# A change to a kernel

A Trainium2 kernel in raw Bass. Each change is traced through the code before it is run; then its result is given, and at the end why.

## The inputs

From the reference program:

~~~python
D_MODEL = 1024
BATCH = 1
SEQ = 256
DEPTH = 2
MEM_LEN = 256
HEAD_DIM = 128
A_HEADS = 8
B_HEADS = 8
A_WIDTH = A_HEADS * HEAD_DIM
B_WIDTH = B_HEADS * HEAD_DIM
EVEN_WIDTH = A_WIDTH + B_WIDTH
EVEN_IN = 3 * A_WIDTH + 3 * B_WIDTH + EVEN_WIDTH
C_WIDTH = D_MODEL
C_BLOCKS = 8
C_BLOCK_DIM = C_WIDTH // C_BLOCKS
CONV_WIDTH = 4
RG_C = 8.0
D_HEADS = 8
D_WIDTH = D_HEADS * HEAD_DIM
ODD_WIDTH = C_WIDTH + D_WIDTH
ODD_IN = C_WIDTH + 3 * D_WIDTH + ODD_WIDTH
HGRN_CHUNK = 32
RET_CHUNK = 64
MOBA_BLOCK = 256
MOBA_TOPK = 3
MOBA_QCHUNK = 16
ROPE_THETA = 500000.0
ROPE_DIM = HEAD_DIM // 4
RET_THETA = 10000.0
XA_HEADS = 4
XA_HEAD_DIM = 128
XA_WIDTH = XA_HEADS * XA_HEAD_DIM
N_EVEN = (DEPTH + 1) // 2
N_ODD = DEPTH // 2
EPS = 1e-6
kernel_name = 'hybrid_hgrn2_moba_rglru_retention'
~~~

The reference program's inputs, by name, type and shape:

~~~text
x: float32 [1, 256, 1024]
mem: float32 [1, 256, 1024]
positions: int32 [1, 256]
hgrn_lb_logits: float32 [3, 1024]
ev_norm: float32 [1, 1024]
ev_w_in: float32 [1, 1024, 8192]
ev_hgrn_gain: float32 [1, 1024]
ev_w_out: float32 [1, 2048, 1024]
od_norm: float32 [1, 1024]
od_w_in: float32 [1, 1024, 6144]
od_conv_w: float32 [1, 4, 1024]
od_conv_b: float32 [1, 1024]
od_rg_wa: float32 [1, 8, 128, 128]
od_rg_ba: float32 [1, 1024]
od_rg_wx: float32 [1, 8, 128, 128]
od_rg_bx: float32 [1, 1024]
od_rg_lambda: float32 [1, 1024]
od_ret_gain: float32 [1, 1024]
od_ret_bias: float32 [1, 1024]
od_w_out: float32 [1, 2048, 1024]
xa_norm: float32 [2, 1024]
xa_mem_norm: float32 [2, 1024]
xa_wq: float32 [2, 1024, 512]
xa_wkv: float32 [2, 1024, 1024]
xa_wo: float32 [2, 512, 1024]
final_norm: float32 [1024]
~~~

## The kernel

This version passes the check below. Parts that the changes do not touch are left out, as marked.

~~~python
from contextlib import ExitStack
import numpy as np
import concourse.bass as bass
from concourse import mybir
F32 = mybir.dt.float32
F32R = mybir.dt.float32r
I32 = mybir.dt.int32
ALU = mybir.AluOpType
ACT = mybir.ActivationFunctionType
AX_X = mybir.AxisListType.X
P = 128
S = 256
D = 1024
KC = D // P
T = S // P
# ... lines 16 to 36 left out
SLABS = []
for _g in range(2):
    SLABS += [("A", "f", "F", _g), ("A", "i", "T", _g), ("A", "q", "F", _g), ("A", "z", "F", _g)]
for _g in range(2):
    SLABS += [("B", "q", "F", _g), ("B", "k", "F", _g), ("B", "v", "T", _g), ("B", "z", "F", _g)]
SLABS += [("OUT0", (0, 0), "T", 0), ("OUT0", (0, 1), "T", 0), ("OUT0", (1, 0), "T", 0), ("OUT0", (1, 1), "T", 0)]
SLABS += [("XA0", "k", "F", 0), ("XA0", "q", "F", 0), ("XA0", "v", "T", 0), ("XA0", "o", "W", 0), ("XA1", "k", "F", 0)]
for _g in range(2):
    SLABS += [("C", "x", "F", _g), ("C", "z", "F", _g)]
for _g in range(2):
    SLABS += [("D", "q", "F", _g), ("D", "k", "F", _g), ("D", "v", "T", _g), ("D", "z", "F", _g)]
SLABS += [("OUT1", (0, 0), "T", 0), ("OUT1", (0, 1), "T", 0), ("OUT1", (1, 0), "T", 0), ("OUT1", (1, 1), "T", 0)]
SLABS += [("XA1", "v", "T", 0), ("XA1", "q", "F", 0), ("XA1", "o", "W", 0)]
NSLAB = len(SLABS)
def slab(stage, part, g=0):
    return [n for n, s in enumerate(SLABS) if s[0] == stage and s[1] == part and s[3] == g][0]
TURN = {}
_t = 0
for _n, (_stage, _part, _kind, _g) in enumerate(SLABS):
    if _stage[:3] == "OUT" and _part[0] == 1:
        TURN[_n] = TURN[_n - 2]
# ... lines 58 to 63 stand in the diff
            return ctx.enter_context(nc.sbuf_tensor(name, shape, dt))
        def sem(name):
            return ctx.enter_context(nc.semaphore(name))
# ... lines 67 to 69 left out
        xT_hi = sb("xT_hi", [P, KC, S], F32R)
        xT_lo = sb("xT_lo", [P, KC, S], F32R)
        y_hi = sb("y_hi", [P, 2 * KC, S], F32R)
        y_lo = sb("y_lo", [P, 2 * KC, S], F32R)
        x_sb = sb("x_residual", [P, T, D])
        memT = sb("memT", [P, KC, S])
        W = sb("work", [P, 6, 1024])
        v_sb = sb("v_rows", [P, T, 512])
# ... lines 78 to 84 left out
        ident = sb("ident", [P, P])
# ... lines 86 to 99 left out
        st = sb("stats", [P, 64])
        def wview(i, n=1):
            return W[:, i:i + n, :].rearrange("p a b -> p (a b)")
        mem_rows = shared[:, :].rearrange("p (t d) -> p t d", t=T)
# ... lines 104 to 107 left out
        fgain = wview(1)
        kx = scan_mask[:, :].rearrange("p (h t) -> p h t", h=4)
        proj = [ctx.enter_context(nc.psum_tensor(f"proj{i}", [P, 512], F32)) for i in range(4)]
        head = [ctx.enter_context(nc.psum_tensor(f"head{i}", [P, 512], F32)) for i in range(4)]
        first_landed = [sem(f"first_landed{q}") for q in range(4)]
        w_landed = [sem(f"w_landed{i}") for i in range(2)]
# ... lines 114 to 119 stand in the diff
        mem_landed = sem("mem_landed")
        gain_landed = sem("gain_landed")
# ... lines 122 to 124 left out
        fgain_landed = sem("fgain_landed")
        out_landed = sem("out_landed")
# ... lines 127 to 140 left out
        row_normed = sem("row_normed")
        sumsq = sem("sumsq")
        inv_ready = sem("inv_ready")
        rstd_ready = sem("rstd_ready")
        normed = sem("normed")
        turned = sem("turned")
        memT_ready = sem("memT_ready")
        xT_hi_ready = sem("xT_hi_ready")
        xT_lo_ready = sem("xT_lo_ready")
        mn_hi_ready = sem("mn_hi_ready")
        mn_lo_ready = sem("mn_lo_ready")
        x_added = sem("x_added")
# ... lines 153 to 197 left out
        last_sumsq = sem("last_sumsq")
        last_root = sem("last_root")
# ... lines 200 to 205 stand in the diff
            return W[:, i, :].rearrange("p (h r c) -> p h r c", h=4, r=4)
        def param(name, k):
            c = PARAM_AT[name] + k
            return prm[:, c:c + 1]
        def dram_slab(n):
            stage, part, kind, g = SLABS[n]
# ... lines 212 to 230 left out
        def raw_quarter(n, q):
            kind = SLABS[n][2]
            r = raw[:, n % 2, :]
            if kind == "F":
                return r.rearrange("p (k c) -> p k c", k=KC)[:, :, P * q:P * q + P]
            if kind == "T":
# ... lines 237 to 239 left out
        def ring_quarter(ring, n, q):
            return ring[:, q, :].rearrange("p (k c) -> p k c", k=KC if SLABS[n][2] == "F" else 2)
        def bank(n, u, half=0):
            return proj[2 * ((TURN[n] + half) % 2) + u]
        def free_of(n, u, half=0):
# ... lines 245 to 250 stand in the diff
                return late_row.rearrange("p (h t) -> p h t", h=4)
            return blocks((4, 4, 3, 3, 2, None, 2, 2)[i])
        def conv_out(g):
            if g:
                return v_sb[:, :, :].rearrange("p t c -> p (t c)").rearrange("p (h t) -> p h t", h=4)
            return blocks(2)
        block = ctx.enter_context(nc.Block())
        @block.sync
        def _(sp):
            for t in range(T):
                sp.dma_start(x_sb[:, t, :], I["x"][0][P * t:P * t + P, :]).then_inc(x_landed[t], 16)
            def first_quarter(q):
                sp.dma_start(raw_quarter(0, q), dram_slab(0)[:, :, P * q:P * q + P]).then_inc(first_landed[q], 16)
            for q in range(4):
                first_quarter(q)
            for n in range(1, NSLAB):
                if n == 2:
                    sp.dma_start(const[:], I["shape_constants"]).then_inc(pos_landed, 16)
                    sp.dma_start(memT[:, 0, :].bitcast(I32), I["positions"].broadcast_to([P, S])).then_inc(pos_landed, 16)
                if n >= 2:
                    sp.wait_ge(lo_ready, 4 * (n - 1))
                if n == slab("B", "z", 0):
                    sp.dma_start(mem_rows, I["mem"][0].rearrange("(t p) d -> p t d", p=P)).then_inc(mem_landed, 16)
                if n == slab("C", "x", 0):
                    for m, name in enumerate(("od_rg_wa", "od_rg_wx")):
                        for g in range(2):
                            sp.dma_start(rg_w[:, 2 * g + m], I[name][0][4 * g:4 * g + 4].rearrange(
                                "h i j -> i h j")).then_inc(rg_landed[g], 16)
                sp.dma_start(raw[:, n % 2, :].rearrange("p (k c) -> p k c", k=4 if SLABS[n][2] == "W" else KC),
                             dram_slab(n)).then_inc(w_landed[n % 2], 16)
# ... lines 281 to 292 stand in the diff
            pool.memset(ident[:], 0.0)
            pool.drain()
            pool.affine_select(out=ident[:], in_=ident[:], compare_op=ALU.not_equal, fill=1.0, base=0,
# ... lines 296 to 298 left out
            for name, rows in PARAM_ROWS[1:]:
                src = I[name]
                src = (src.rearrange("(k p) -> k p", p=P) if len(src.shape) == 1 else
                       src.rearrange("a (k p) -> (a k) p", p=P) if len(src.shape) == 2 else
                       src.rearrange("a b (k p) -> (a b k) p", p=P))
                r = PARAM_AT[name]
                t = r // P
                pool.dma_start(prm_rows[r - P * t:r - P * t + rows, t, :], src).then_inc(prm_landed, 16)
# ... lines 307 to 360 left out
            rg_products(0)
            y_low(4)
# ... lines 363 to 368 stand in the diff
                n, q = divmod(4 * n + q + 3, 4)
                if n >= NSLAB:
                    return
                if n == 0:
                    act.wait_ge(first_landed[q], 16)
                elif q == 0:
                    act.wait_ge(w_landed[n % 2], 16 * ((n + 1) // 2))
                if n >= 1:
                    act.wait_ge(quarter_used, 4 * (n - 1) + q + 1)
                act.activation(ring_quarter(w_hi, n, q), raw_quarter(n, q), ACT.Copy).then_inc(hi_ready, 1)
            def square_half(i, src, c):
                if i > 1 and c == 0:
                    act.wait_ge(inv_ready, i - 1)
                for t in range(T):
                    act.drain()
                    last = act.activation(junk[:, 0:512], src[:, t, 512 * c:512 * c + 512], ACT.Square,
                                          accum_out=st[:, 2 * c + t:2 * c + t + 1])
                last.then_inc(sumsq, 1)
            def root(i):
                act.wait_ge(inv_ready, i)
                act.activation(st[:, 6:8], st[:, 4:6], ACT.Sqrt).then_inc(rstd_ready, 1)
            def xT_high(i, j0, gain, gk):
                for k in range(KC):
                    if k % 2 == 0:
                        act.wait_ge(turned, j0 + k // 2 + 1)
                    act.activation(xT_hi[:, k, :], head[k // 2][:, S * (k % 2):S * (k % 2) + S], ACT.Copy,
                                   scale=param(gain, gk + k)).then_inc(xT_hi_ready, 1)
            def mn_high(layer):
                for k in range(KC):
                    act.activation(y_hi[:, k, :], memT[:, k, :], ACT.Copy,
                                   scale=param("xa_mem_norm", KC * layer + k)).then_inc(mn_hi_ready, 1)
            def silu(n):
                i = {"A": 0, "B": 2, "C": 4, "D": 6}[SLABS[n][0]] + SLABS[n][3]
# ... lines 402 to 409 left out
            def copy_bank(n, u, dst, s):
                filled(act, n, u)
                act.activation(dst, bank(n, u)[:], ACT.Copy).then_inc(s, 1)
                act.drain().then_inc(free_of(n, u), 1)
            def v_rows(n):
                for t in range(T):
                    copy_bank(n, t, v_sb[:, t, :], v_ready)
            def y_high(i):
                G = i % 4
                act.wait_ge(y_ready, i + 1)
                act.activation(y_hi[:, 4 * G:4 * G + 4, :], y_src(i), ACT.Copy).then_inc(y_hi_ready, 1)
            def row_factor(t):
# ... lines 422 to 425 left out
                act.activation(st[:, 4 + t:5 + t], st[:, t:t + 1], ACT.Sqrt, scale=1.0 / D,
                               bias=st[:, 60:61]).then_inc(row_root, 1)
# ... lines 428 to 434 left out
            act.activation(prm[:, 0:KC], proj[2][:, 0:KC], ACT.Copy).then_inc(prm_ready, 1)
# ... lines 436 to 443 left out
            act.activation(prm[:, KC:], proj[2][:, KC:N_ROWS], ACT.Copy).then_inc(prm_ready, 1)
# ... lines 445 to 448 left out
            def squares_a(g):
                for u in range(2):
                    act.wait_ge(o_psum, 2 * g + u + 1)
                    act.activation(W[:, 5, 512 * u:512 * u + 512], head[u][:], ACT.Square).then_inc(o_square, 1)
# ... lines 453 to 458 left out
            def forget_gate(f, g, u):
                filled(act, f, u)
                act.activation(W[:, 0, 512 * u:512 * u + 512], bank(f, u)[:], ACT.Sigmoid).then_inc(f_sig, 1)
# ... lines 462 to 500 left out
            def softmax_exp(i, h, moba):
                act.wait_ge(row_max, i)
                for t in range(T):
# ... lines 504 to 508 left out
                    src = pr if moba else head[h][:, 256 * t:256 * t + 256]
                    act.activation(pr, src, ACT.Exp, bias=st[:, 24 + c:25 + c], scale=SCALE,
                                   accum_out=st[:, 32 + c:33 + c]).then_inc(probs, 1)
            def turn_rows_packed(n, u, w, s):
                filled(act, n, u)
                if w == 0 and u == 0:
                    act.wait_ge(k_ready, SLABS[n][3])
# ... lines 516 to 518 left out
                copy_bank(n, u, W[:, w, 512 * u:512 * u + 512], s)
            def stage_b(g):
                q, k, v, z = (slab("B", c, g) for c in "qkvz")
                ahead(q, 0)
                silu(slab("A", "z", 1) if g == 0 else slab("B", "z", 0))
# ... lines 524 to 534 left out
                    rstd_a(1)
                else:
# ... lines 537 to 547 stand in the diff
                ahead(v, 0)
# ... lines 549 to 560 stand in the diff
                ahead(z, 1)
                softmax_exp(8 * g + 4, 1, True)
# ... lines 563 to 566 left out
            def turned_probs(i, h, cols):
                act.wait_ge(probs_turned, i)
                act.activation(wview(4, 2)[:, cols * h:cols * h + cols], head[h][:, 0:cols], ACT.Copy
                               ).then_inc(probsT_ready, 1)
            def cross_high(layer, u):
                act.wait_ge(o_psum, 8 + 2 * layer + (4 if layer else 0) + u + 1)
                act.activation(y_hi[:, KC + 2 * u:KC + 2 * u + 2, :], head[u][:].rearrange("p (h t) -> p h t", h=2),
                               ACT.Copy).then_inc(y_hi_ready, 1)
            def query(nq, h):
                act.wait_ge(quarter_used, 4 * nq + h + 1)
                act.activation(blocks(0)[:, h, :], bank(nq, h % 2, h // 2)[:, 0:S], ACT.Copy).then_inc(q_rows, 1)
                act.drain().then_inc(free_of(nq, h % 2, h // 2), 1)
            def first_cross():
                nk, nq, nv, no = (slab("XA0", c) for c in "kqvo")
# ... lines 581 to 609 left out
            def last_cross():
                nv, nq, no = (slab("XA1", c) for c in "vqo")
# ... lines 612 to 637 left out
            def norm_high(i):
                act.preload_act_table(ACT.Sqrt)
                act.wait_ge(x_added, 4 * (i - 1))
                square_half(i, x_sb, 1)
                root(i)
            def out_stage(name, layer, i):
# ... lines 644 to 667 left out
                act.wait_ge(x_added, 4 * (i - 1) - 2)
# ... lines 669 to 671 left out
            def wo_stage(no, i):
                for q in range(4):
# ... lines 674 to 676 left out
                    if q == 3:
                        act.wait_ge(x_added, 4 * (i - 1) - 2)
# ... lines 679 to 721 left out
            def root_c(g):
                act.wait_ge(one_minus, g + 1)
                act.activation(wview(3), wview(3), ACT.Sqrt).then_inc(root_ready, 1)
            def stage_c(g):
                cx, z = slab("C", "x", g), slab("C", "z", g)
                cxp = wview(0, 2)[:, 0:4 * (S + 3)].rearrange("p (h t) -> p h t", h=4)
                def rows(u):
# ... lines 729 to 731 left out
                    act.activation(cxp[:, 2 * u:2 * u + 2, 3:S + 3], bank(cx, u)[:].rearrange("p (h t) -> p h t", h=2),
                                   ACT.Copy).then_inc(cx_ready, 1)
# ... lines 734 to 763 left out
            def dm(g, h):
# ... lines 765 to 767 left out
                act.activation(dmask[:, h, :], dist[:], ACT.Exp, scale=const[:, C_LOG_G + i:C_LOG_G + i + 1],
                               bias=st[:, 61:62]).then_inc(dmask_ready, 1)
# ... lines 770 to 775 left out
            def stage_d(g):
# ... lines 777 to 825 left out
                for u in range(2):
                    act.wait_ge(o_psum, 10 + 2 * g + u + 1)
                    act.activation(W[:, 5, 512 * u:512 * u + 512], head[u][:], ACT.Square).then_inc(o_square, 1)
# ... lines 829 to 835 left out
            act.preload_act_table(ACT.Sqrt)
            def last_square(t, c):
                act.wait_ge(x_added, 12 + 2 * t + c + 1)
                act.drain()
                act.activation(junk[:, 0:512], x_sb[:, t, 512 * c:512 * c + 512], ACT.Square,
                               accum_out=st[:, 2 * c + t:2 * c + t + 1]).then_inc(last_sumsq, 1)
            def root_of_tile(t):
                act.wait_ge(first_half_ms, t + 1)
                act.drain()
                act.activation(st[:, 6 + t:7 + t], st[:, 2 + t:3 + t], ACT.Sqrt, scale=1.0 / D,
                               bias=st[:, 4 + t:5 + t]).then_inc(last_root, 1)
            def scaled(t, c):
                act.wait_ge(last_rstd, t + 1)
                act.activation(x_sb[:, t, 512 * c:512 * c + 512], W[:, 2 + t, 512 * c:512 * c + 512], ACT.Copy,
                               scale=st[:, 8 + t:9 + t]).then_inc(fin_act, 1)
            last_square(0, 0)
# ... lines 852 to 862 stand in the diff
            def ahead(n, q):
                n, q = divmod(4 * n + q + 3, 4)
                if n >= NSLAB:
                    return
# ... lines 867 to 882 stand in the diff
                                                 st[:, 6 + t:7 + t], None, ALU.mult)
# ... lines 884 to 890 stand in the diff
            def mn_low(layer, use, ks):
                for k in ks:
                    dve.wait_ge(mn_hi_ready, KC * use + k + 1)
                    dve.scalar_tensor_tensor(out=y_lo[:, k, :], in0=memT[:, k, :],
                                             scalar=param("xa_mem_norm", KC * layer + k),
                                             in1=y_hi[:, k, :].bitcast(F32),
                                             op0=ALU.mult, op1=ALU.subtract).then_inc(mn_lo_ready, 1)
            def add_turn(n, c, half=0):
                for t in range(T):
                    filled(dve, n, t, half)
                    dve.tensor_tensor(x_sb[:, t, 512 * c:512 * c + 512], bank(n, t, half)[:],
                                      x_sb[:, t, 512 * c:512 * c + 512], ALU.add).then_inc(x_added, 1)
                dve.drain().then_inc(free_of(n, 0, half), 1)
                dve.nop().then_inc(free_of(n, 1, half), 1)
            dve.memset(st[:, 60:61], EPS)
            dve.memset(st[:, 61:62], float(np.log(SCALE)))
# ... lines 907 to 914 left out
            for t in range(T):
# ... lines 916 to 918 left out
                for c in range(2):
                    dve.tensor_scalar(mem_rows[:, t, 512 * c:512 * c + 512], x_sb[:, t, 512 * c:512 * c + 512],
                                      st[:, 6 + t:7 + t], None, ALU.mult).then_inc(row_normed, 1)
# ... lines 922 to 1021 left out
            def stage_a(g):
# ... lines 1023 to 1079 left out
                for h in range(4):
                    dve.wait_ge(att_psum, 4 * g + h + 1)
                    dve.copy_predicated(att[:, h, :], seen[:], head[h][:, 0:3 * P]).then_inc(att_ready, 1)
# ... lines 1083 to 1124 left out
            def gated_b(g):
                dve.wait_ge(z_ready, 2 * (3 + g))
                for u in range(2):
                    dve.wait_ge(o_psum, 4 + 2 * g + u + 1)
                    last = dve.tensor_tensor(W[:, 3, 512 * u:512 * u + 512], head[u][:],
                                             zs[:, 2 * u:2 * u + 2, :].rearrange("p h t -> p (h t)"), ALU.mult)
                last.then_inc(y_ready, 1)
            def stage_b(g):
                q, k, v, z = (slab("B", c, g) for c in "qkvz")
# ... lines 1134 to 1138 left out
                    gated_b(0)
                ahead(k, 0)
# ... lines 1141 to 1149 stand in the diff
                ahead(v, 2)
                ahead(v, 3)
# ... lines 1152 to 1173 left out
            def first_cross():
                nk, nq, nv, no = (slab("XA0", c) for c in "kqvo")
# ... lines 1176 to 1199 left out
            def last_cross():
                nv, nq, no = (slab("XA1", c) for c in "vqo")
# ... lines 1202 to 1311 left out
            def rope_full(n, u, w, done, i):
                dve.wait_ge(halves_swapped, i)
                src = bank(n, u)[:].rearrange("p (h t) -> p h t", h=2)
                dst = blocks(w)[:, 2 * u:2 * u + 2, :]
# ... lines 1316 to 1319 left out
                dve.tensor_tensor(dst, dst, tmp, ALU.add).then_inc(done, 1)
# ... lines 1321 to 1335 left out
            def decayed(g, hs):
                for h in hs:
# ... lines 1338 to 1340 left out
                    dve.tensor_tensor(att[:, h, :], head[h][:, 0:384], dmask[:, h, :], ALU.mult).then_inc(att_ready, 1)
            def centred_rows(n, t):
                filled(dve, n, t)
                src = bank(n, t)[:].rearrange("p (h d) -> p h d", h=4)
                dve.tensor_reduce(v_sum[:, t, :, 0], src, AX_X, ALU.add)
                dve.drain()
                dve.scalar_tensor_tensor(out=v_sb[:, t, :].rearrange("p (h d) -> p h d", h=4),
                                         in0=v_sum[:, t, :, :].broadcast_to([P, 4, P]), scalar=-1.0 / P, in1=src,
                                         op0=ALU.mult, op1=ALU.add).then_inc(v_ready, 1)
                dve.drain().then_inc(free_of(n, t), 1)
            def stage_d(g):
                q, k, v, z = (slab("D", c, g) for c in "qkvz")
# ... lines 1353 to 1355 left out
                    gated_d(0)
                ahead(q, 2)
# ... lines 1358 to 1365 stand in the diff
                if g == 0:
                    one_minus_a2(1)
# ... lines 1368 to 1380 left out
                ahead(z, 3)
            def add_last(t, c):
# ... lines 1383 to 1390 stand in the diff
                dve.tensor_scalar(st[:, 4 + t:5 + t], st[:, t:t + 1], 1.0 / D, EPS, ALU.mult, ALU.add
                                  ).then_inc(first_half_ms, 1)
            def factor(t):
                dve.wait_ge(last_root, t + 1)
                dve.reciprocal(st[:, 8 + t:9 + t], st[:, 6 + t:7 + t]).then_inc(last_rstd, 1)
            def scaled(t, c):
                dve.drain()
                dve.tensor_scalar(x_sb[:, t, 512 * c:512 * c + 512], W[:, 2 + t, 512 * c:512 * c + 512],
                                  st[:, 8 + t:9 + t], None, ALU.mult).then_inc(fin_ready, 1)
            stage_c(0)
            stage_c(1)
            stage_d(0)
# ... lines 1403 to 1416 stand in the diff
        @block.tensor
        def _(pe):
# ... lines 1419 to 1425 left out
            def quarter_f(n, q, x_hi=xT_hi, x_lo=xT_lo, norm=None, four_banks=False, ks=range(KC)):
                if four_banks:
                    u, half, col = q % 2, q // 2, 0
                    if ks[0] == 0:
# ... lines 1430 to 1435 left out
                dst = bank(n, u, half)[:, col:col + S]
                wh, wl = ring_quarter(w_hi, n, q), ring_quarter(w_lo, n, q)
                for k in ks:
                    if norm is not None:
                        pe.wait_ge(xT_lo_ready, KC * norm + k + 1)
                    pe.matmul(dst, wh[:, k, :], x_hi[:, k, :], start=(k == 0), stop=False)
                    pe.matmul(dst, wh[:, k, :], x_lo[:, k, :], start=False, stop=False)
                    last = pe.matmul(dst, wl[:, k, :], x_hi[:, k, :], start=False, stop=(k == KC - 1))
                if ks[-1] == KC - 1:
                    last.then_inc(quarter_used, 1)
            def quarter_t(n, q, x_hi, x_lo, k0, half=0, start=True, stop=True):
                first = start and (q % 2 == 0 if SLABS[n][2] == "W" else q == 0)
                final = stop and (q % 2 == 1 if SLABS[n][2] == "W" else q == 3)
                if first:
                    for t in range(T):
# ... lines 1451 to 1453 left out
                for t in range(T):
                    dst = bank(n, t, half)[:]
                    tok = slice(P * t, P * t + P)
                    for k in range(2):
# ... lines 1458 to 1463 stand in the diff
                if pair == 0:
# ... lines 1465 to 1467 left out
                dst = bank(n, t, half)[:]
                tok = slice(P * t, P * t + P)
                for k in range(2):
                    kc = KC + 2 * pair + k
                    pe.matmul(dst, y_hi[:, kc, tok], wh[:, k, :], start=(pair == 0 and k == 0), stop=False)
                    pe.matmul(dst, y_lo[:, kc, tok], wh[:, k, :], start=False, stop=False)
                    last = pe.matmul(dst, y_hi[:, kc, tok], wl[:, k, :], start=False, stop=(pair == 1 and k == 1))
                if pair:
                    last.then_inc(last_filled, 1)
            def slab_f(n, qs=range(4), x=(xT_hi, xT_lo), norm=None):
                for q in qs:
                    quarter_f(n, q, x[0], x[1], norm=norm if q == 0 else None)
            def slab_t(n, qs=range(4), x=(xT_hi, xT_lo), k0=0, start=True, stop=True):
                for q in qs:
                    quarter_t(n, q, x[0], x[1], k0 + 2 * q, start=start, stop=stop)
            def turn_rows(src, norm, ks=range(KC)):
                for k in ks:
                    if k % 4 == 0:
                        pe.wait_ge(normed, 2 * norm + k // 4 - 1)
                    for t in range(T):
                        last = pe.transpose(head[k // 2][:, S * (k % 2) + P * t:S * (k % 2) + P * t + P],
                                            src[:, t, P * k:P * k + P], ident[:])
                    if k % 2:
                        last.then_inc(turned, 1)
            def warm_up(n):
                for _ in range(n):
                    pe.matmul(proj[3][:, 0:P], ident[:], ident[:], start=True, stop=True)
            pe.wait_ge(masks_ready, 1)
            warm_up(6)
            pe.wait_ge(gain_landed, 16)
# ... lines 1498 to 1503 stand in the diff
                                        mem_rows[:, t, P * k:P * k + P], ident[:])
                    if t and k % 2:
                        last.then_inc(turned, 1)
            def first_quarter_products(n):
                take_bank(n, 0)
                pe.wait_ge(hi_ready, 1)
                dst = bank(n, 0)[:, 0:S]
                wh, wl = ring_quarter(w_hi, n, 0), ring_quarter(w_lo, n, 0)
                for k in range(KC):
                    pe.wait_ge(xT_lo_ready, k + 1)
                    pe.matmul(dst, wh[:, k, :], xT_hi[:, k, :], start=(k == 0), stop=False)
                    pe.matmul(dst, wh[:, k, :], xT_lo[:, k, :], start=False, stop=False)
                pe.wait_ge(first_lo, 1)
                for k in range(KC):
# ... lines 1518 to 1524 stand in the diff
                pe.wait_ge(prm_landed, 16 * (len(PARAM_ROWS) - 1))
                pe.transpose(proj[2][:, 0:P], prm_rows[:, 0, :], ident[:])
                pe.transpose(proj[2][:, P:N_ROWS], prm_rows[0:N_ROWS - P, 1, :], ident[0:N_ROWS - P, 0:N_ROWS - P]
                             ).then_inc(prm_turned, 1)
                slab_f(n, [2, 3])
# ... lines 1530 to 1536 left out
            def mean_square_a(g):
                for u in range(2):
                    pe.wait_ge(o_square, 2 * g + u + 1)
                    pe.matmul(head[2 + u][:], avg[:], W[:, 5, 512 * u:512 * u + 512], start=True, stop=True
# ... lines 1541 to 1578 left out
            def values_out(h, spans):
                dst = head[h // 2][:, S * (h % 2):S * (h % 2) + S]
# ... lines 1581 to 1599 left out
            def stage_b(g):
                q, k, v, z = (slab("B", c, g) for c in "qkvz")
                if g == 0:
                    slab_f(q, [0])
                    mean_square_a(1)
                    slab_f(q, [1, 2, 3])
                    slab_f(k)
                    slab_t(v)
                else:
                    slab_f(q, [0, 1])
                    turn_probs_b(0)
                    slab_f(q, [2])
# ... lines 1612 to 1621 stand in the diff
                pe.wait_ge(q_ready, g + 1)
                pe.wait_ge(k_ready, g + 1)
                pe.wait_ge(y_ready, 2 + g)
                for h in range(4):
                    pe.matmul(head[h][:, 0:P], W[:, 0, S * h:S * h + P], W[:, 1, S * h:S * h + P],
                              start=True, stop=True)
                    pe.matmul(head[h][:, P:3 * P], W[:, 0, S * h + P:S * h + S], W[:, 1, S * h:S * h + S],
                              start=True, stop=True).then_inc(scores, 1)
                slab_f(z, [1, 2, 3])
            def out_proj(name, layer):
                n = slab(name, (0, 0))
                done = 4 if layer == 0 else 10
                pe.wait_ge(y_lo_ready, done - 2)
                slab_t(n, [0], x=(y_hi, y_lo), stop=False)
                if layer:
                    mean_square_d(1)
                slab_t(n, [1], x=(y_hi, y_lo), stop=False)
# ... lines 1639 to 1648 left out
            def score(h, layer):
# ... lines 1650 to 1652 left out
                for t in range(T):
                    last = pe.matmul(head[h][:, S * t:S * t + S], W[:, 0, S * h + P * t:S * h + P * t + P],
                                     kx[:, h, :], start=True, stop=True)
                last.then_inc(scores, 1)
            def turn_probs(h, layer):
                pe.wait_ge(probs_norm, 8 + 4 * layer + h + 1)
                for t in range(T):
                    for kt in range(T):
                        last = pe.transpose(head[h][:, S * kt + P * t:S * kt + P * t + P],
                                            wview(2, 2)[:, 512 * h + S * t + P * kt:512 * h + S * t + P * kt + P],
                                            ident[:])
# ... lines 1664 to 1668 left out
                if h % 2:
                    last.then_inc(o_psum, 1)
# ... lines 1671 to 1678 stand in the diff
                        score(q - 1, 0)
                slab_t(nv, [0], x=(y_hi, y_lo))
                score(3, 0)
                slab_t(nv, [1, 2], x=(y_hi, y_lo))
                for h in range(2):
                    turn_probs(h, 0)
                slab_t(nv, [3], x=(y_hi, y_lo))
# ... lines 1686 to 1690 left out
                for q in range(4):
                    if q < 2:
                        pe.wait_ge(y_lo_ready, 5 + q)
                    quarter_t(no, q, y_hi, y_lo, KC + 2 * (q % 2), half=q // 2)
# ... lines 1695 to 1702 stand in the diff
                query(1)
                score(0, 1)
# ... lines 1705 to 1729 left out
                for t in range(T):
# ... lines 1731 to 1734 left out
            stage_b(0)
            stage_b(1)
# ... lines 1737 to 1744 stand in the diff
                    for h in range(4):
                        if m == 0 and h % 2 == 0:
                            pe.wait_ge(xf_ready, 2 * g + h // 2 + 1)
                        last = pe.matmul(head[2 * m + h // 2][:, S * (h % 2):S * (h % 2) + S], rg_w[:, 2 * g + m, h, :],
# ... lines 1749 to 1751 left out
            def stage_c(g):
                cx, z = slab("C", "x", g), slab("C", "z", g)
                slab_f(cx, norm=2 if g == 0 else None)
                slab_f(z)
# ... lines 1756 to 1824 left out
~~~

## The check

Each version is built for the chip and then run in the instruction-level simulator with its race detector on. The run must end, and the outputs must be finite and agree with the reference within bounds. A version can fail by a data race, a semaphore race, a deadlock, NaN or inf, wrong values, a read of memory that it has not written, or a refusal by the build. The simulator fills memory that was never written with NaN and refuses most reads of bytes that still belong to an earlier tile.

## Change 1, to the kernel above

~~~diff
--- before.py
+++ after.py
@@ -58,6 +58,8 @@
     else:
         TURN[_n] = _t
         _t += 2 if _kind == "W" or (_stage[:2] == "XA" and _part == "q") else 1
+ROW_SLABS = [n for n, (_stage, _part, _kind, _g) in enumerate(SLABS)
+             if _kind == "T" and not (_stage[:3] == "OUT" and _part[0] == 0)]
 def hybrid_trunk(nc, I, out):
     with ExitStack() as ctx:
         def sb(name, shape, dt=F32):
@@ -114,6 +116,7 @@
         hi_ready = sem("hi_ready")
         lo_ready = sem("lo_ready")
         quarter_used = sem("quarter_used")
+        first_tile_filled = sem("first_tile_filled")
         bank_free = [sem(f"bank_free{i}") for i in range(4)]
         x_landed = [sem(f"x_landed{t}") for t in range(T)]
         a_squared = sem("a_squared")
@@ -200,6 +203,8 @@
         last_rstd = sem("last_rstd")
         fin_ready = sem("fin_ready")
         fin_act = sem("fin_act")
+        fin_pool = sem("fin_pool")
+        first_tile_gained = sem("first_tile_gained")
         def blocks(i):
             return W[:, i, :].rearrange("p (h t) -> p h t", h=4)
         def pairs(i):
@@ -245,6 +250,9 @@
             return bank_free[2 * ((TURN[n] + half) % 2) + u]
         def filled(eng, n, u, half=0):
             kind = SLABS[n][2]
+            if kind == "T" and u == 0:
+                eng.wait_ge(first_tile_filled, ROW_SLABS.index(n) + 1)
+                return
             eng.wait_ge(quarter_used, 4 * n + (2 * u + 2 if kind == "F" else 2 * half + 2 if kind == "W" else 4))
         def y_src(i):
             if i == 5:
@@ -281,12 +289,12 @@
             sp.wait_ge(turned, 4 * 5)
             sp.dma_start(fgain, I["final_norm"].rearrange("(a d) -> a d", a=1).broadcast_to([P, D])
                          ).then_inc(fgain_landed, 16)
-            sp.wait_ge(fin_act, 1)
-            sp.dma_start(out[0][0:P, 0:512], x_sb[:, 0, 0:512]).then_inc(out_landed, 16)
             sp.wait_ge(fin_ready, 1)
             sp.dma_start(out[0][0:P, 512:1024], x_sb[:, 0, 512:1024]).then_inc(out_landed, 16)
             sp.wait_ge(fin_ready, 2)
             sp.dma_start(out[0][P:S, 0:512], x_sb[:, 1, 0:512]).then_inc(out_landed, 16)
+            sp.wait_ge(fin_pool, 1)
+            sp.dma_start(out[0][0:P, 0:512], x_sb[:, 0, 0:512]).then_inc(out_landed, 16)
             sp.wait_ge(out_landed, 16 * 4)
         @block.gpsimd
         def _(pool):
@@ -363,6 +371,16 @@
             rg_products(1)
             for i in range(5, 8):
                 y_low(i)
+            def first_tile_gain(c):
+                pool.wait_ge(x_added, 12 + c + 1)
+                pool.tensor_tensor(W[:, 2, 512 * c:512 * c + 512], x_sb[:, 0, 512 * c:512 * c + 512],
+                                   fgain[:, 512 * c:512 * c + 512], ALU.mult).then_inc(first_tile_gained, 1)
+            pool.wait_ge(fgain_landed, 16)
+            first_tile_gain(0)
+            first_tile_gain(1)
+            pool.wait_ge(last_rstd, 1)
+            pool.drain()
+            pool.tensor_scalar(x_sb[:, 0, 0:512], W[:, 2, 0:512], st[:, 8:9], None, ALU.mult).then_inc(fin_pool, 1)
         @block.scalar
         def _(act):
             def ahead(n, q):
@@ -537,11 +555,11 @@
                     act.wait_ge(mem_landed, 16)
                     square_half(1, mem_rows, 0)
                     square_half(1, mem_rows, 1)
+                    act.preload_act_table(ACT.Sqrt)
                 ahead(k, 2)
+                if g:
+                    root(1)
                 turn_rows_packed(k, 0, 1, k_rows)
-                if g:
-                    act.preload_act_table(ACT.Sqrt)
-                    root(1)
                 ahead(k, 3)
                 if g == 0:
                     y_high(1)
@@ -549,12 +567,12 @@
                 turn_rows_packed(k, 1, 1, k_rows)
                 ahead(v, 1)
                 ahead(v, 2)
+                ahead(v, 3)
                 if g:
                     for j in range(4):
                         act.wait_ge(turned, 4 + j + 1)
                         act.activation(memT[:, 2 * j:2 * j + 2, :], head[j][:].rearrange("p (k t) -> p k t", k=2),
                                        ACT.Copy).then_inc(memT_ready, 1)
-                ahead(v, 3)
                 ahead(z, 0)
                 v_rows(v)
                 softmax_exp(8 * g + 2, 0, True)
@@ -852,11 +870,10 @@
             last_square(0, 1)
             root_of_tile(0)
             last_square(1, 0)
-            scaled(0, 0)
             last_square(1, 1)
             root_of_tile(1)
             scaled(1, 1)
-            act.wait_ge(fin_act, 2)
+            act.wait_ge(fin_act, 1)
             act.dma_start(out[0][P:S, 512:1024], x_sb[:, 1, 512:1024]).then_inc(out_landed, 16)
         @block.vector
         def _(dve):
@@ -867,16 +884,20 @@
                 dve.wait_ge(hi_ready, 4 * n + q + 1)
                 dve.tensor_tensor(ring_quarter(w_lo, n, q), raw_quarter(n, q),
                                   ring_quarter(w_hi, n, q).bitcast(F32), ALU.subtract).then_inc(lo_ready, 1)
-            def rstd(i):
+            def rstd(i, wait=True):
                 dve.wait_ge(sumsq, 2 * (i + 1))
                 dve.tensor_tensor(st[:, 4:6], st[:, 0:2], st[:, 2:4], ALU.add)
                 dve.drain()
                 dve.tensor_scalar(st[:, 4:6], st[:, 4:6], 1.0 / D, EPS, ALU.mult, ALU.add)
                 dve.drain()
                 dve.reciprocal(st[:, 4:6], st[:, 4:6]).then_inc(inv_ready, 1)
-                dve.wait_ge(rstd_ready, i + 1)
-            def norm_rows(i, src, dst):
-                rstd(i - 1)
+                if wait:
+                    dve.wait_ge(rstd_ready, i + 1)
+            def norm_rows(i, src, dst, factor=True):
+                if factor:
+                    rstd(i - 1)
+                else:
+                    dve.wait_ge(rstd_ready, i)
                 for c in range(2):
                     for t in range(T):
                         last = dve.tensor_scalar(dst[:, t, 512 * c:512 * c + 512], src[:, t, 512 * c:512 * c + 512],
@@ -884,7 +905,7 @@
                     last.then_inc(normed, 1)
             def xT_low(i, gain, gk):
                 for k in range(KC):
-                    dve.wait_ge(xT_hi_ready, KC * i + k - k % 2 + 2)
+                    dve.wait_ge(xT_hi_ready, KC * i + k + 1 if i == 0 else KC * i + k - k % 2 + 2)
                     dve.scalar_tensor_tensor(out=xT_lo[:, k, :], in0=head[k // 2][:, S * (k % 2):S * (k % 2) + S],
                                              scalar=param(gain, gk + k), in1=xT_hi[:, k, :].bitcast(F32),
                                              op0=ALU.mult, op1=ALU.subtract).then_inc(xT_lo_ready, 1)
@@ -1141,9 +1162,11 @@
                 ahead(k, 1)
                 if g == 0:
                     gated_a(1)
+                if g:
+                    rstd(0, wait=False)
                 ahead(k, 2)
                 if g:
-                    norm_rows(1, mem_rows, mem_rows)
+                    norm_rows(1, mem_rows, mem_rows, factor=False)
                 rope_moba(0, q_rows, q_ready, 2 * g + 2, k, 3)
                 ahead(v, 0)
                 rope_moba(1, k_rows, k_ready, 2 * g + 2, v, 1)
@@ -1358,8 +1381,8 @@
                 rope_full(q, 0, 0, q_ready, 4 * g + 1)
                 ahead(q, 3)
                 ahead(k, 0)
+                ahead(k, 1)
                 rope_full(q, 1, 0, q_ready, 4 * g + 2)
-                ahead(k, 1)
                 ahead(k, 2)
                 rope_full(k, 0, 1, k_ready, 4 * g + 3)
                 ahead(k, 3)
@@ -1383,8 +1406,9 @@
                 dve.wait_ge(last_filled, 2 * t + c + 1)
                 dve.tensor_tensor(x_sb[:, t, 512 * c:512 * c + 512], bank(NSLAB - 1, t, c)[:],
                                   x_sb[:, t, 512 * c:512 * c + 512], ALU.add).then_inc(x_added, 1)
-                dve.drain()
-                dve.tensor_tensor(W[:, 2 + t, 512 * c:512 * c + 512], x_sb[:, t, 512 * c:512 * c + 512],
+            def last_gain(c):
+                dve.drain()
+                dve.tensor_tensor(W[:, 3, 512 * c:512 * c + 512], x_sb[:, 1, 512 * c:512 * c + 512],
                                   fgain[:, 512 * c:512 * c + 512], ALU.mult)
             def mean_of_first_half(t):
                 dve.wait_ge(last_sumsq, 2 * t + 1)
@@ -1403,14 +1427,17 @@
             stage_d(1)
             out_stage("OUT1", 1, 2)
             last_cross()
-            dve.wait_ge(fgain_landed, 16)
             add_last(0, 0)
             mean_of_first_half(0)
             add_last(0, 1)
             add_last(1, 0)
-            mean_of_first_half(1)
+            dve.wait_ge(fgain_landed, 16)
+            last_gain(0)
             factor(0)
             add_last(1, 1)
+            mean_of_first_half(1)
+            last_gain(1)
+            dve.wait_ge(first_tile_gained, 2)
             scaled(0, 1)
             factor(1)
             scaled(1, 0)
@@ -1458,6 +1485,8 @@
                         pe.matmul(dst, x_hi[:, k0 + k, tok], wh[:, k, :], start=first and k == 0, stop=False)
                         pe.matmul(dst, x_lo[:, k0 + k, tok], wh[:, k, :], start=False, stop=False)
                         last = pe.matmul(dst, x_hi[:, k0 + k, tok], wl[:, k, :], start=False, stop=final and k == 1)
+                    if t == 0 and final and SLABS[n][2] == "T":
+                        last.then_inc(first_tile_filled, 1)
                 last.then_inc(quarter_used, 1)
             def last_products(q, t):
                 n, pair, half = NSLAB - 1, q // 2, q % 2
@@ -1498,6 +1527,8 @@
             pe.transpose(proj[2][:, 0:KC], prm_rows[0:KC, 0, :], ident[0:KC, 0:KC]).then_inc(prm_turned, 1)
             for t in range(T):
                 for k in range(KC):
+                    if k == 0:
+                        warm_up(3 if t else 5)
                     if k % 4 == 0:
                         pe.wait_ge(row_normed, 2 * t + k // 4 + 1)
                     last = pe.transpose(head[k // 2][:, S * (k % 2) + P * t:S * (k % 2) + P * t + P],
@@ -1518,7 +1549,6 @@
                     last = pe.matmul(dst, wl[:, k, :], xT_hi[:, k, :], start=False, stop=(k == KC - 1))
                 last.then_inc(quarter_used, 1)
             def first_slab(n):
-                warm_up(10)
                 first_quarter_products(n)
                 slab_f(n, [1])
                 pe.wait_ge(prm_ready, 1)
@@ -1612,10 +1642,10 @@
                     out_b(0)
                     slab_f(q, [3])
                     slab_f(k)
-                    slab_t(v, [0])
+                    slab_t(v, [0, 1])
                     pe.wait_ge(y_ready, 3)
                     turn_rows(mem_rows, 1)
-                    slab_t(v, [1, 2, 3])
+                    slab_t(v, [2, 3])
                 slab_f(z, [0])
                 if g:
                     pe.wait_ge(memT_ready, 4)
@@ -1671,8 +1701,9 @@
             def first_cross():
                 nk, nq, nv, no = (slab("XA0", c) for c in "kqvo")
                 pe.wait_ge(mn_lo_ready, KC)
-                slab_f(nk, x=(y_hi, y_lo))
+                slab_f(nk, [0, 1, 2], x=(y_hi, y_lo))
                 turn_rows(W[:, 0:2, :], 2)
+                slab_f(nk, [3], x=(y_hi, y_lo))
                 for q in range(4):
                     quarter_f(nq, q, norm=1 if q == 0 else None, four_banks=True)
                     if q >= 1:
@@ -1695,8 +1726,9 @@
             def last_cross():
                 nv, nq = (slab("XA1", c) for c in "vq")
                 pe.wait_ge(mn_lo_ready, KC * 3)
-                slab_t(nv, x=(y_hi, y_lo))
+                slab_t(nv, [0, 1, 2], x=(y_hi, y_lo))
                 turn_rows(W[:, 0:2, :], 4)
+                slab_t(nv, [3], x=(y_hi, y_lo))
                 def query(q, ks=range(KC)):
                     quarter_f(nq, q, norm=3 if q == 0 else None, four_banks=True, ks=ks)
                 query(0)
@@ -1737,8 +1769,9 @@
             out_proj("OUT0", 0)
             first_cross()
             pe.wait_ge(mn_lo_ready, 2 * KC)
-            slab_f(slab("XA1", "k"), x=(y_hi, y_lo))
+            slab_f(slab("XA1", "k"), [0, 1, 2], x=(y_hi, y_lo))
             turn_rows(W[:, 0:2, :], 3)
+            slab_f(slab("XA1", "k"), [3], x=(y_hi, y_lo))
             def gates(g):
                 pe.wait_ge(rg_landed[g], 32)
                 for m in range(2):
~~~

### Trace

1. The hunks, in order.
- `ROW_SLABS`: lists the "T" slabs except OUT slabs with part `(0, c)`.
- New semaphores: `first_tile_filled`, `fin_pool`, `first_tile_gained`.
- `filled`: for kind "T" and u == 0 it waits on `first_tile_filled`.
- SP: the store of x_sb tile 0, columns 0:512, moves last and waits on `fin_pool`.
- Pool: computes W[:, 2] from x_sb tile 0 and fgain, then scales columns 0:512.
- ACT stage B: preload of Sqrt and `root(1)` move earlier; `ahead(v, 3)` moves before the memT copies.
- ACT tail: `scaled(0, 0)` goes and the wait becomes `fin_act` 1.
- DVE: `rstd` and `norm_rows` are split; `xT_low` gets a finer wait for i == 0; `ahead(k, 1)` moves in stage D; the tail is reordered.
- PE: the `first_tile_filled` increment; warm-ups on proj[3] move; mem `turn_rows` goes after v quarter 1; the turns with norm 2, 3 and 4 go before quarter 3.

2. Does `first_tile_filled` count as `ROW_SLABS` does? The increment is guarded by `t == 0 and final and SLABS[n][2] == "T"`, with `final = stop and ... q == 3`. The first OUT halves are called with `stop=False`, so they never increment, matching their exclusion. A, B, D and XA v-type slabs give one each. The first entry, ("A","i",0), waits for 1, and each later entry waits for its index plus one. PE runs slabs in list order where printed. The calls for the second OUT halves are left out; the name and guard fit one final each. W slabs are outside both sides.

3. Can the reader of tile 0 collide with PE still writing tile 1? `bank(n, 0)` and `bank(n, 1)` are different proj tensors. The increment sits on the last t = 0 matmul, and the Trainium skill's TensorE page says matmuls complete in program order. `copy_bank`, `centred_rows` and `add_turn` for u == 1 still wait `quarter_used` 4n+4. In `add_turn` both banks are freed after both adds. Closed.

4. Stage B, g = 1: is there a cycle through `root(1)`? ACT now runs the mem squares (`sumsq` reaches 2), `ahead(k, 2)`, then `root(1)` waiting `inv_ready` 1. DVE runs `rstd(0, wait=False)` after `ahead(k, 1)`, waiting `sumsq` 2*(0+1) = 2. The squares precede the root, so DVE needs nothing ACT issues after it. ACT's `ahead(k, 2)` converts v quarter 1 and waits `quarter_used` 4k+2, which PE meets from earlier quarters. `norm_rows(1, ..., factor=False)` waits `rstd_ready` 1, the old value. It overwrites mem_rows only after the squares read them, by `sumsq`. Closed.

5. Can `ahead(v, 3)` before the memT copies block? It is (z, 2), needing `quarter_used` 4v+3, so PE must finish v quarter 2. PE does v 0 and 1, waits `y_ready` 3, turns mem_rows, then does v 2 and 3. The turn waits `normed` 1 and 2, from DVE after `root(1)`. ACT produced v quarter 2 in `ahead(k, 3)` and quarter 3 in `ahead(v, 0)`, both before this point. DVE's low part of v quarter 2 is tied to the first rope call, fed by q_rows already issued, and that of quarter 3 follows it. PE asks `memT_ready` 4 only after z quarter 0, converted by `ahead(v, 1)`. No cycle in the printed lines.

6. `xT_low` for i = 0 now waits for k + 1, so for k = 0 it waits for 1, for k = 4 it waits for 5, for k = 7 it waits for 8. The data needed, xT_hi[:, k], is ready at that count. A real suspicion remains: ACT's k = 1 reads `head[0][:, 256:512]` while DVE's k = 0 reads `head[0][:, 0:256]`. The old wait of 2 kept the engines out of one bank for the even k. The Trainium skill's PSUM page says ScalarE-read against VectorE-read in one bank and quadrant raises a collision on the chip. No bytes are written by either access, so there is no write for an ordering detector to pair. Whether the simulator's bank check counts two reads does not follow from the printed code. The ACT call for i = 0 is left out. This stays open as the chief risk.

7. Startup warm-ups: `warm_up(3 if t else 5)` writes `proj[3][:, 0:P]` from ident after `masks_ready`. Parameter transposes use proj[2], slab 0 uses proj[0] and proj[1], and slab 1 reaches proj[3] later on the same PE queue. No printed line reads proj[3] at that time. Closed.

8. Stage D `ahead(k, 1)` before `rope_full(q, 1, ...)`: it converts v quarter 0 and needs ACT to have seen `quarter_used` 4k+1. PE's first k quarter uses the other bank pair from q by `TURN`. ACT's stage D order is left out, so no cycle can be shown; the printed lines give no dependence of k quarter 0 on the second rope.

9. Turns before quarter 3: `turn_rows(..., 2)` waits `normed` 3 and 4. A cycle would need the norm to wait for nk quarter 3. The norm chain is x_added, `square_half`, `root`, `norm_rows`, and x_added comes from the preceding output slab. In `norm_high` the wait is `x_added`, with none on nk. After the turn PE goes straight to quarter 3 without asking for the xT copies. Norms 3 and 4 have the same form. The old contents of head were consumed before `normed`, since x_added follows products that needed `y_lo_ready`. The DVE order in those stages is left out; nothing printed contradicts it.

10. Tail, tile 0. `add_last(0, 0)` gives x_added 13, `add_last(0, 1)` gives 14; `first_tile_gain` waits 12+c+1, the same values. It reads fgain after `fgain_landed` 16. Operands are SBUF, legal for GpSimd. W[:, 2] held cross-attention probabilities, consumed by PE before `last_filled`, which precedes x_added. Pool then waits `last_rstd` 1 and drains before overwriting x_sb[:, 0, 0:512]. ACT's square of those bytes precedes `root_of_tile(0)`, which drains and feeds `factor(0)`. Both Pool steps keep each partition on its own core. SP stores after `fin_pool` 1.

11. Tail, DVE and ACT. `scaled(0, 1)` waits `first_tile_gained` 2, so W[:, 2, 512:1024] is written and Pool has finished reading that x_sb half. `last_gain(0)` and `last_gain(1)` drain first and fill both halves of W[:, 3]. ACT's `scaled(1, 1)` waits `last_rstd` 2; the drain in `scaled(0, 1)` lies between `last_gain(1)` and `factor(1)`, so W[:, 3] has landed. `factor(0)` needs `last_root` 1, reached from x_added 14 and `first_half_ms` 1, both earlier on DVE. `mean_of_first_half(1)` needs `last_sumsq` 3 after x_added 15. `fin_act` now reaches 1, which is what ACT waits for. Four stores still make 64.

12. Weighing. Counts, new Pool accesses and tail order close on printed waits. The riskiest new access is Pool's overwrite of x_sb tile 0, closed by `pool.wait_ge(last_rstd, 1)` and the drain. The residual danger, first in time, is two readers in one head bank under the finer `xT_low` wait; if counted it would be a bank conflict, but no write takes part. Unseen stage orders are a smaller risk. The forecast is a pass with moderate confidence.

Verdict before the run: it passes the check (chance of passing: 64 in 100).

### Result

The version failed with a data race.

~~~text
PsumBankConflict: PSUM bank conflict (core 0): DVE READ(head0) and the earlier Activation READ(head0) both use PSUM bank 4, partitions 0-31, and nothing orders them: the earlier instruction is Activation instruction #9 and engine DVE is only synchronized with Activation instructions through #8.
Prior Instruction I-277 : ACT Activation out=[dt.float32r@xT_hi_set+256:[[2048, 128], [1, 256]]] in=[dt.float32@head0_set+256:[[512, 128], [1, 256]], 0, dt.float32@prm_set+1:[[160, 128], [1, 1]], 0] func=ActivationFunctionType.Copy  update:S[xT_hi_ready]++1
Current Instruction I-1311 : DVE TensorScalarPtr wait:S[xT_hi_ready]>=1 out=[dt.float32r@xT_lo_set:[[2048, 128], [1, 256]]] in=[dt.float32@head0_set:[[512, 128], [1, 256]], dt.float32@prm_set:[[160, 128], [1, 1]], dt.float32@xT_hi_set:[[2048, 128], [1, 256]]] op0=AluOpType.mult reverse0=False op1=AluOpType.subtract reverse1=False apply_transpose=False is_tensor_scalar_addr=False is_scalar_tensor_tensor=True is_tensor_tensor_scan=False negate_second_output=False  update:S[xT_lo_ready]++1
~~~

## Trying a fix

Step 6 of the trace found this as its open risk: the finer `xT_low` wait. The message's DVE wait of 1 is k = 0, reading `head0` columns 0:256, while Activation #9 is k = 1, reading `head0` from 256; DVE is synchronized only through #8. The bank check counts two reads.

~~~diff
--- before.py
+++ after.py
@@ -906,5 +906,5 @@
             def xT_low(i, gain, gk):
                 for k in range(KC):
-                    dve.wait_ge(xT_hi_ready, KC * i + k + 1 if i == 0 else KC * i + k - k % 2 + 2)
+                    dve.wait_ge(xT_hi_ready, KC * i + k - k % 2 + 2)
                     dve.scalar_tensor_tensor(out=xT_lo[:, k, :], in0=head[k // 2][:, S * (k % 2):S * (k % 2) + S],
                                              scalar=param(gain, gk + k), in1=xT_hi[:, k, :].bitcast(F32),
~~~

With the paired wait restored for every norm, DVE reads `head[k // 2]` only after both Activation reads of that bank have signalled: k = 0 and k = 1 both wait for 2. The count reaches 8 per norm as before, and Activation never waits on `xT_lo_ready` in the printed lines, so no cycle arises. What remains is a second fault hidden behind this early one, in stage orders left out or in the reordered tail, where Pool is new. Chance of passing: 77 in 100.

The patched version passed the check.

The run confirms that the old paired wait closes the bank conflict and that no second fault shows in this check; the patched version was not run on a chip. The patch cures the fault with no more order than the kernel had before the change. It gives up one line of the change: at the first norm, DVE's even k again waits for ACT's odd k of that bank. The other hunks passed together; none was tested alone.

## Why change 1 failed

Two engines may not access one PSUM bank in the same quadrant unordered, reads against reads included: the Trainium skill's PSUM page gives the rule. Before the change, `KC * i + k - k % 2 + 2` held DVE back until both of ACT's reads of `head[k // 2]` were done. On a chip, that page reports an error and mostly wrong data for such reads if they overlap.

The trace in hindsight. Step 6 found the exact pair and cited the right rule, then discounted it: "No bytes are written by either access, so there is no write for an ordering detector to pair." The check also counts two unordered reads of one bank. The step set the call site left out against a verdict, but the printed `xT_high` loop was enough: it waits on `turned` only before an even k and increments once per k, so nothing orders its read at k = 1 before DVE's at k = 0. Step 12 then ranked this open conflict below a pass.

The runs showed no second fault.

To carry over. When a wait between two of TensorE, ScalarE and VectorE is loosened, compare the PSUM banks and quadrants that both engines touch without an order, not the columns: two unordered accesses of one bank and quadrant by different engines are a conflict, even if both are reads.
